# A change to a kernel

A Trainium2 kernel in raw Bass. Each change is traced through the code before it is run; then its result is given, and at the end why.

## The inputs

From the reference program:

~~~python
D_MODEL = 1024
BATCH = 1
SEQ = 256
DEPTH = 2
HEAD_DIM = 64
LRU_WIDTH = D_MODEL // 2
LRU_BLOCKS = LRU_WIDTH // HEAD_DIM
SB_HEADS = D_MODEL // 256
FOX_HEADS = D_MODEL // 256
SB_WIDTH = SB_HEADS * HEAD_DIM
FOX_WIDTH = FOX_HEADS * HEAD_DIM
D_MIX = LRU_WIDTH + SB_WIDTH + FOX_WIDTH
CONV_WIDTH = 4
LRU_C = 8.0
D_FF = 2816
Q_BLOCK = 128
N_SUB = 3
EPS = 1e-6
SPLIT_SIZES = (LRU_WIDTH, LRU_WIDTH,
               SB_WIDTH, SB_WIDTH, SB_WIDTH,
               FOX_WIDTH, FOX_WIDTH, FOX_WIDTH,
               FOX_HEADS)
N_IN = sum(SPLIT_SIZES)
SPLIT_POINTS = tuple(int(v) for v in np.cumsum(SPLIT_SIZES)[:-1])
CHUNK = 64
NEG_INF = -1e30
N_MIXERS = 4
GROUP_W = D_MODEL // N_MIXERS
D_MIX_2 = N_MIXERS * GROUP_W
POOL_WINDOWS = (2, 4, 8, 16)
N_POOL_GROUPS = len(POOL_WINDOWS)
POOL_GROUP = GROUP_W // N_POOL_GROUPS
CA_HEADS = GROUP_W // HEAD_DIM
CA_LEFT_CHUNKS = 8
CA_MAX_REL = 256
CA_REL_SIZE = CHUNK + CA_MAX_REL
SA_HEADS = GROUP_W // HEAD_DIM
def setup_inputs(seed=0):
    out = dict(first_inputs(seed))
    for name, value in second_inputs(seed + 1).items():
        if name != "x":
            out[name + "_2"] = value
    return out
def setup_inputs(seed=0):
    import zlib
    import numpy as np
    out = dict(_drawn_inputs(seed))
    spreads = {}
    factors = {'b_rgate': 8.0,
     'b_igate': 8.0,
     'g_mix_2': 3.311,
     'pool_scale_2': 4.66,
     'ca_rel_2': 2.877,
     'mla_g_cq_2': 8.0,
     'mla_g_ckv_2': 7.61,
     'g_group_2': 4.321,
     'g_ffn_2': 4.576}
    for name, (base, spread) in spreads.items():
        noise = np.random.default_rng([zlib.crc32(name.encode()), seed]).standard_normal(out[name].shape)
        drawn = base * np.exp(spread * noise) if base else spread * noise
        out[name] = jnp.asarray(drawn.astype(out[name].dtype))
    for name, factor in factors.items():
        out[name] = (out[name] * factor).astype(out[name].dtype)
    return out
~~~

## The kernel

This version passes the check below. Parts that the changes do not touch are left out, as marked.

~~~python
from contextlib import ExitStack
import numpy as np
import concourse.bass as bass
from concourse import mybir
F32 = mybir.dt.float32
F32R = mybir.dt.float32r
ALU = mybir.AluOpType
ACT = mybir.ActivationFunctionType
AX = mybir.AxisListType
D = 1024
S = 256
KD = 8
# ... lines 13 to 23 left out
    at, out = 0, {}
# ... lines 25 to 39 left out
VEC, NVEC = columns(VEC_SPEC)
SUBS = [("ffn", 0, 0), ("mix1", 0, 1), ("ffn", 0, 2), ("ffn", 1, 0), ("mix1", 1, 1), ("ffn", 1, 2),
# ... lines 42 to 55 left out
NADA = 120
FFN_AT = {n: j for j, n in enumerate(n for n in range(NSUB) if SUBS[n][0] == "ffn")}
ATT0 = {1: 0, 4: 2, 6: 4, 8: 10}
TR0 = {1: 0, 4: 3, 6: 6, 8: 15}
# ... lines 60 to 67 stand in the diff
def ada_halves(n, t):
    halves = range(2 * ADA_N[n])
    ticks = NF - 3 if n == NSUB - 1 else NTICK["ffn"] - 3
    return [half_panel(n, q) for q in halves if 3 + q * ticks // len(halves) == t]
def build(nc, A):
    ctx = ExitStack()
    with ctx:
        def sb(name, shape, dtype=F32):
            return ctx.enter_context(nc.sbuf_tensor(name, shape, dtype))
        def sem(name):
            return ctx.enter_context(nc.semaphore(name))
        PS = ctx.enter_context(nc.psum_tensor("PS", [128, 8, 512], F32))
# ... lines 80 to 88 left out
        SQ = sb("SQ", [128, KD, S])
# ... lines 90 to 93 left out
        VC = sb("VC", [128, NVEC])
        MOD = sb("MOD", [128, 240])
        AB = sb("AB", [128, 88])
        SM_ = sb("SMALL", [128, 188])
# ... lines 98 to 104 left out
        s_slot = [sem(f"s_slot{i}") for i in range(NSLOT)]
        s_const, s_const_rest, s_vec, s_xload = sem("s_const"), sem("s_const_rest"), sem("s_vec"), sem("s_xload")
        s_gates, s_mlaw, s_poolw = sem("s_gates"), sem("s_mlaw"), sem("s_poolw")
        s_toe_sa, s_toe_ca, s_out = sem("s_toe_sa"), sem("s_toe_ca"), sem("s_out")
        s_toe_hi, s_toe_lo = sem("s_toe_hi"), sem("s_toe_lo")
        s_hi, s_lo, s_half = sem("s_hi"), sem("s_lo"), sem("s_half")
        s_cload, s_cspread, s_cb, s_mod, s_modh = (sem("s_" + k) for k in ("cload", "cspread", "cb", "mod", "modh"))
        s_astep, s_dstep = sem("s_astep"), sem("s_dstep")
        s_xr, s_xg, s_xgl, s_fss, s_frs, s_fa, s_fd = (sem("s_" + k) for k in ("xr", "xg", "xgl", "fss", "frs", "fa", "fd"))
        s_cc, s_mod0, s_ab0 = (sem("s_" + k) for k in ("cc", "mod0", "ab0"))
        s_xt, s_x0, s_sq, s_ss, s_r = sem("s_xt"), sem("s_x0"), sem("s_sq"), sem("s_ss"), sem("s_r")
        s_xn, s_hh, s_hl = sem("s_xn"), sem("s_hh"), sem("s_hl")
        s_ab, s_yh, s_yl, s_psum, s_free, s_early = (sem("s_" + k) for k in ("ab", "yh", "yl", "psum", "free", "early"))
        s_pstep, s_lamr = sem("s_pstep"), sem("s_lamr")
        s_silu, s_glu, s_ah, s_al = sem("s_silu"), sem("s_glu"), sem("s_ah"), sem("s_al")
        s_op, s_x = sem("s_op"), sem("s_x")
        s_lam, s_lame, s_wfa, s_exact = sem("s_lam"), sem("s_lame"), sem("s_wfa"), sem("s_exact")
        s_prep, s_wfh, s_zero1, s_zero2 = sem("s_prep"), sem("s_wfh"), sem("s_zero1"), sem("s_zero2")
        s_proj = sem("s_proj")
        s_asc, s_amx, s_aex = sem("s_asc"), sem("s_amx"), sem("s_aex")
        s_atr, s_apt, s_apv = sem("s_atr"), sem("s_apt"), sem("s_apv")
        s_gnsq, s_gnsum, s_gnss, s_gnr = sem("s_gnsq"), sem("s_gnsum"), sem("s_gnss"), sem("s_gnr")
        s_gny, s_gnh, s_gnl = sem("s_gny"), sem("s_gnh"), sem("s_gnl")
        s_u, s_gate, s_gelusq, s_gelup, s_gelu, s_sig, s_lrut, s_lrue = (sem("s_" + k) for k in (
            "u", "gate", "gelusq", "gelup", "gelu", "sig", "lrut", "lrue"))
        s_om, s_mult, s_ylru = sem("s_om"), sem("s_mult"), sem("s_ylru")
        s_wf, s_fabs, s_fln, s_F = sem("s_wf"), sem("s_fabs"), sem("s_fln"), sem("s_F")
        s_fxsq, s_fxss, s_fxr, s_fox = sem("s_fxsq"), sem("s_fxss"), sem("s_fxr"), sem("s_fox")
        s_z, s_zl, s_zs, s_zh, s_zr, s_cum, s_ze, s_spv, s_fsel = (sem("s_" + k) for k in (
            "z", "zl", "zs", "zh", "zr", "cum", "ze", "spv", "fsel"))
        s_tk, s_relu, s_wsum, s_sel = sem("s_tk"), sem("s_relu"), sem("s_wsum"), sem("s_sel")
        s_savt, s_sav, s_krp, s_gcq, s_msq, s_mss, s_mr, s_rq, s_mn, s_rope, s_qkr = (sem("s_" + k) for k in (
            "savt", "sav", "krp", "gcq", "msq", "mss", "mr", "rq", "mn", "rope", "qkr"))
        s_mq, s_mk, s_mv, s_mkv, s_mlamask = (sem("s_" + k) for k in ("mq", "mk", "mv", "mkv", "mlamask"))
# ... lines 139 to 144 stand in the diff
        def vec(name, i=0, n=1):
            return VC[:, VEC[name] + i:VEC[name] + i + n]
        ident, ones, bd, partner, causal = (const(n) for n in (
            "ident", "ones", "bd", "partner", "causal"))
        eps = const("eps")
        ident1 = identr[:, :].bitcast(F32)
        one = const("one")
        chunk_of = (const("chunk")[:, 128:256], const("chunk")[:, 0:256])
        def v3(ap, a):
            return ap.rearrange("p (a s) -> p a s", a=a)
# ... lines 155 to 217 left out
        SBV = v3(scr(512), 2)
        FXV = v3(scr(512), 2)
        PT = v3(scr(1536), 3)
        SBL = [v3(scr(768), 2) for _ in range(2)]
        Scratch.at = max(Scratch.at, 2 * NF * S + 1536)
# ... lines 223 to 239 left out
        Scratch.at = SCR_N - 512
        JK = scr(256)
        Scratch.at = 0
        scr(4096)
        YH = nc.alloc_sbuf_tensor_at("YH", [128, KD, S], F32R, offset=scr_at)
        YL = nc.alloc_sbuf_tensor_at("YL", [128, KD, S], F32R, offset=scr_at + 4 * KD * S)
# ... lines 246 to 270 left out
        Scratch.at = max(Scratch.at, 2 * NF * S + 1536)
# ... lines 272 to 283 left out
        OT = [SQ[:, 4 + i, :] for i in range(4)]
        XG = v3(SCR[:, 13000:15048], KD)
        OUT = SCR[:, 15200:17248].rearrange("p (t d) -> p t d", t=2)
        stat = [SM_[:, 32 + 16 * i:48 + 16 * i] for i in range(4)]
# ... lines 288 to 294 left out
        def softmax_of(t):
            return v3(P_SM[t], 4)
# ... lines 297 to 312 left out
        def ends_in(n, u):
            kt = depth_of(n)
# ... lines 315 to 328 left out
        def out_banks(n, r):
            return (((0, 1, 2, 3), (4, 5, 0, 1)) if SUBS[n][0] == "mix1" else ((0, 1), (2, 3, 0, 1)))[r]
        def out_bank2(n, r, c):
# ... lines 332 to 345 stand in the diff
            e.dma_start(VC[:, :], A["vecs"]).then_inc(s_vec, 16)
            e.dma_start(CN[:, FIRST:], A["consts"][:, FIRST:]).then_inc(s_const, 16)
            crow = A["crow"]
# ... lines 349 to 378 left out
        def _(e):
# ... lines 380 to 383 left out
            def table_rest(k, low, table, high):
                for h in range(4):
                    e.wait_ge(s_toe_hi, 4 * k + h + 1)
                    e.tensor_tensor(low[:, h, :], table[:, h, :], high[:, h, :].bitcast(F32), ALU.subtract).then_inc(s_toe_lo, 1)
# ... lines 388 to 392 left out
            def square_sums(m):
                for c in range(1, KD if m < NSUB else KD - 1):
# ... lines 395 to 397 left out
                    e.tensor_tensor(SQ[:, c, :], SQ[:, c - 1, :], SQ[:, c, :], ALU.add).then_inc(s_psum, 1)
            def softplus():
                z, x, s_, q_, p_ = SM_[:, 128:136], SM_[:, 136:144], SM_[:, 164:172], SM_[:, 172:180], SM_[:, 180:188]
                count = 0
                def step(ins):
                    nonlocal count
                    count += 1
                    ins.then_inc(s_pstep, 1)
                    e.wait_ge(s_pstep, count)
# ... lines 407 to 424 left out
            def forget_rests():
                for l in range(2):
                    e.wait_ge(s_wfa, l + 1)
                    e.tensor_tensor(WF[:, l, 32:64], vec(f"wf{l}", 0, 32), WF[:, l, 0:32].bitcast(F32), ALU.subtract).then_inc(s_wfh, 1)
            def wide_pools(n):
                l, cnt = SUBS[n][1], v3(const("cnt"), 2)
                count = 5 * l
                def step(ins):
                    nonlocal count
                    count += 1
                    ins.then_inc(s_pwide, 1)
                    e.wait_ge(s_pwide, count)
                e.wait_ge(s_zero2, 6)
                e.wait_ge(s_proj, PROJ0[n] + 7)
# ... lines 439 to 446 left out
                e.tensor_tensor(U2[:, 1, :], U2[:, 1, :], PU[:, 1, 16:272], ALU.subtract).then_inc(s_pmixg, 1)
            cleared = [(buf, 0.0) for buf in (QH, KH, SAK, PU, TSA)] + [(TCA, -BIG)]
            def remainders(n):
                j = FFN_AT[n]
                for f in range(NF):
                    e.wait_ge(s_ah, NF * j + f + 1)
                    e.tensor_tensor(AL[:, f, :], G6[:, 3 + f % 3, :], AH[:, f, :].bitcast(F32), ALU.subtract).then_inc(s_al, 1)
# ... lines 454 to 458 left out
            for n, (kind, l, _) in enumerate(SUBS):
                if n > 0:
                    e.wait_ge(s_xn, 8 * n + 1)
                if kind == "ffn":
                    remainders(n)
                if kind == "mix1":
# ... lines 465 to 470 stand in the diff
                    row = A[f"pscale{l}"]
                    e.dma_start(PSR, bass.AP(tensor=row.tensor, offset=row.offset, ap=[[0, 128], [1, 256]])).then_inc(s_poolw, 16)
                    wide_pools(n)
# ... lines 474 to 481 left out
                if n == 7:
                    e.wait_ge(s_asc, ATT0[6] + 6)
# ... lines 484 to 489 left out
        def _(e):
            def mm(out, lhsT, rhs, start=True, stop=True, skip=False):
                return e.matmul(out, lhsT, rhs, start=start, stop=stop, skip_group_check=skip)
# ... lines 493 to 629 left out
            def columns(n, u, b, freed, between=None):
                if freed:
                    e.wait_ge(s_proj, PROJ0[n] + freed)
# ... lines 633 to 636 left out
            def tokens(n, u, b, freed, between):
                e.wait_ge(s_proj, PROJ0[n] + freed)
# ... lines 639 to 655 left out
            def turned_out(n, o):
                e.wait_ge(s_od, o + 1)
                if tile_ahead(n, o) >= 0:
                    e.wait_ge(s_ol, tile_ahead(n, o) + 1)
                for c in range(2):
                    last = e.transpose(PS[:, turn_bank(n, o), 256 + 128 * c:384 + 128 * c], OT[o % 4][:, 128 * c:128 * c + 128], ident1)
                last.then_inc(s_ot, 1)
            def out_round(n, r, between):
                ks, hr = ROUNDS[SUBS[n][0]][r], down_half(n) + r * len(ROUNDS[SUBS[n][0]][0])
                m8 = 8 * MIX_AT[n]
                for c in range(KD):
# ... lines 667 to 673 left out
                    if r == 0 and c == (6 if SUBS[n][0] == "mix1" else 7):
                        narrow(out, YH[:, ks[0], :])
                    for j, k in enumerate(ks):
                        i = len(ks) * c + j
                        h = hr + i // 8
                        wh, wl = (v3(w, KD) for w in half_of(h))
                        if i % 8 == 0:
# ... lines 681 to 686 stand in the diff
                        mm(out, wh[:, i % 8, :], YL[:, k, :], start=False, stop=False)
                        if i % 8 == 0:
                            e.wait_ge(s_lo, h + 1)
                        last = mm(out, wl[:, i % 8, :], YH[:, k, :], start=False, stop=j == len(ks) - 1)
# ... lines 691 to 707 left out
            def out_proj(n, xh, xl, ready):
                kt = depth_of(n)
# ... lines 710 to 740 left out
            def ffn(n):
# ... lines 742 to 745 left out
                for f in range(BEGIN // 2 if n == 0 else 0, NF):
                    if f >= 5:
                        e.wait_ge(s_glu, NF * j + f - 4)
                    for part in range(2):
# ... lines 750 to 752 left out
                        elif n > 0 and f < 2:
                            early(n, 2 * f + part, 2 + 2 * f + part)
                        else:
                            cols(2 * (UNIT0[n] + f) + part, n, PS[:, up_bank(f), 256 * part:256 * part + 256],
                                 n > 0 and f == 2 and part == 0, part == 0 and f in paced)
# ... lines 758 to 764 stand in the diff
                        e.wait_ge(s_proj, p0 + 2)
                    e.wait_ge(s_u, 4 * l + i + 1)
                    w = SW1.rearrange("p (g i n) -> p g i n", g=2, i=4)
# ... lines 768 to 783 left out
                def fox_score(t):
                    s3 = score_bank(n, (2, 4)[t], t)
                    per = 4 // (t + 1)
                    for h in range(0, 4, per):
                        mm(s3[:, h:h + per, 128 * t:128 * t + 128], identr[:, :],
                           causalr[:, :].rearrange("p (o k) -> p o k", o=1).to_broadcast([128, per, 128]), start=True, stop=False, skip=True)
                    for h in range(4):
# ... lines 791 to 815 stand in the diff
                        rows = slice(64 * j, 64 * j + 64)
                        mm(PS[:, 2 + 2 * p + j, 0:256], SBK[rows, p, 0:128], SBQ[rows, p, :], start=True, stop=False, skip=True)
                    for j in range(2):
                        rows = slice(64 * j, 64 * j + 64)
                        mm(PS[:, 2 + 2 * p + j, 256:384], SBK[rows, p, 128:256], SBQ[rows, p, 128:256],
                           start=False, stop=False, skip=True).then_inc(s_z, 1)
                def stick_sums(p):
                    e.wait_ge(s_zr, 2 * l + p + 1)
                    for h in (2 * p, 2 * p + 1):
                        c = PS[:, 2 + h, 0:384]
                        for part in (SBH[p], SBR[p]):
                            mm(c, ntrir[:, :], part[:, h % 2, :], start=False, stop=False, skip=True)
                        for part in (SBH[p], SBR[p]):
                            mm(c[:, 128:256], nonesr[:, :], part[:, h % 2, 256:384], start=False, stop=False, skip=True)
                        last = mm(v3(c, 3)[:, 0:3:2, :], identr[:, :],
# ... lines 831 to 852 stand in the diff
                columns(n, 2, 0, 0)
                columns(n, 3, 1, 0, lambda: (gate(0), gate(1), forget(range(4))))
                columns(n, 4, 0, 3, lambda: (gate(2), gate(3), forget(range(4, KD))))
# ... lines 856 to 862 left out
                e.wait_ge(s_sig, 4 * l + 4)
                fox_score(0)
                fox_score(1)
# ... lines 866 to 882 stand in the diff
                l = SUBS[n][1]
                h0 = 2 * UNIT0[n]
                a0, r0, p0, o0 = ATT0[n], TR0[n], PROJ0[n], OUT0[n]
                def latent(u, b, freed):
                    e.wait_ge(s_proj, p0 + freed)
# ... lines 888 to 931 left out
                def latent_sums():
# ... lines 933 to 936 left out
                    mm(PS[:, 6, 0:256], ones, MSQ[:, 2, :]).then_inc(s_mss, 1)
# ... lines 938 to 947 left out
                def scores_free(a):
                    if a > a0:
                        e.wait_ge(s_aex, a)
# ... lines 951 to 1107 left out
        def _(e):
            count = {"step": 0, "half": 0}
            def step(ins):
                count["step"] += 1
                ins.then_inc(s_astep, 1)
                e.wait_ge(s_astep, count["step"])
            def lnexp():
                e.preload_act_table_set(LNEXP)
            def hi_half(i):
                u = i // 2
                if u >= len(units):
                    return
                w = units[u][1]
                e.wait_ge(*landed(("half", i, 0)))
                if i >= EXTRA:
                    e.wait_ge(s_half, (i % NSPLIT if i < EXTRA + NSPLIT else i - NSPLIT) + 1)
                e.activation(half_of(i)[0], slot_of(("half", i, 0))[:, 0:w], ACT.Copy).then_inc(s_hi, 1)
            def hi(u):
                hi_half(2 * u)
                hi_half(2 * u + 1)
# ... lines 1128 to 1150 left out
            def renewed(n, c):
# ... lines 1152 to 1162 left out
                if n + 1 == NSUB and c < KD - 1:
                    e.activation(XG[:, c, :], X[:, c, :], ACT.Copy, scale=vec("gfinal", c)).then_inc(s_xg, 1)
            def down(n):
                for u in range(NTICK[SUBS[n][0]])[-depth_of(n) // 2:]:
# ... lines 1167 to 1170 left out
                    if n == 5 and u in (NF + 2, NF + 3):
                        e.wait_ge(s_toe_sa, 32)
                        for h in (0, 1) if u == NF + 2 else (2, 3):
                            e.activation(TSH[:, h, :], TSA[:, h, :], ACT.Copy).then_inc(s_toe_hi, 1)
                    if n in (5, 7) and u in (NF + 4, NF + 5):
                        e.wait_ge(s_toe_ca, 32 if n == 5 else 64)
                        for h in (0, 1) if u == NF + 4 else (2, 3):
                            e.activation(TCH[:, h, :], TCA[:, h, :], ACT.Copy).then_inc(s_toe_hi, 1)
            def ffn(n):
                j = FFN_AT[n]
                def rounded(f):
                    e.wait_ge(s_glu, NF * j + f + 1)
                    e.activation(AH[:, f, :], G6[:, 3 + f % 3, :], ACT.Copy).then_inc(s_ah, 1)
# ... lines 1184 to 1215 left out
                for f in range(2 if n > 0 else 6, NF):
# ... lines 1217 to 1223 left out
                    if n == 0 and f == 16:
                        e.wait_ge(s_const_rest, 16)
                        for exact, k in ((identr, "ident"), (causalr, "causal"), (sbposr, "sbpos"), (revr, "rev"), (ntrir, "ntri"), (nonesr, "nones")):
                            e.activation(exact[:, :], const(k), ACT.Copy).then_inc(s_exact, 1)
# ... lines 1228 to 1242 left out
            def tile_scale(n, o):
                ss, rs = SM_[:, 112 + o % 2:113 + o % 2], SM_[:, 114 + o % 2:115 + o % 2]
                e.wait_ge(s_o, o + 1)
                step(e.activation(JK, OT[o % 4], ACT.Square, accum_out=ss))
                step(e.activation(ss, ss, ACT.Ln, bias=eps, scale=1.0 / 256))
                e.activation(rs, ss, ACT.Exp, scale=-0.5).then_inc(s_oss, 1)
            def tile_out(n, o):
                at, t = OTILES[SUBS[n][0]][o - OUT0[n]]
                e.wait_ge(s_ot, o + 1)
                for c in range(2):
                    last = e.activation(YH[:, at + c, 128 * t:128 * t + 128], PS[:, turn_bank(n, o), 256 + 128 * c:384 + 128 * c], ACT.Copy,
                                        scale=vec(gains_of(n), at + c))
                last.then_inc(s_oh, 1)
# ... lines 1256 to 1262 stand in the diff
                def gate_out(i):
                    e.wait_ge(s_gate, 4 * l + i + 1)
                    for g in range(2):
                        bias = VEC[f"br{l}"] + 4 * g + i
                        last = e.activation(G[:, i, g, :], PS[:, 2 + i, 256 * g:256 * g + 256], ACT.Sigmoid,
                                            bias=VC[:, bias:bias + 1], scale=1.0)
                    last.then_inc(s_sig, 1)
                def stick_logs(p):
# ... lines 1271 to 1274 left out
                    e.activation(l_, l_, ACT.Ln, bias=one, scale=1.0).then_inc(s_zl, 1)
                def stick_high(p):
                    e.wait_ge(s_zs, 2 * l + p + 1)
                    e.activation(SBH[p][:, :, :], SBS[p], ACT.Copy).then_inc(s_zh, 1)
                def stick_weights(p):
                    e.wait_ge(s_cum, 2 * l + p + 1)
                    e.activation(SBL[p], PS[:, 2 + 2 * p:4 + 2 * p, 0:384], ACT.Exp).then_inc(s_ze, 1)
                def exponents(t):
                    p3, s3, st = softmax_of(t), score_bank(n, (2, 4)[t], t), stat[t]
                    e.wait_ge(s_amx, a0 + t + 1)
                    for h in range(4):
                        last = e.activation(p3[:, h, :], s3[:, h, :], ACT.Exp, bias=st[:, h:h + 1], scale=1.0,
                                            accum_out=st[:, 8 + h:9 + h])
                    last.then_inc(s_aex, 1)
# ... lines 1289 to 1294 stand in the diff
                shifted(n, 0, LX[:, 0:2, 3:259])
                hi_half(2 * u0 + 5)
                hi_half(2 * u0 + 6)
                shifted(n, 1, LX[:, 2:4, 3:259])
                hi_half(2 * u0 + 7)
# ... lines 1300 to 1306 left out
                e.wait_ge(s_proj, p0 + 4)
                e.activation(GT, LG, ACT.Square).then_inc(s_gelusq, 1)
# ... lines 1309 to 1325 left out
                e.activation(F1, F1, ACT.Ln, bias=one[0:4, :], scale=1.0).then_inc(s_fln, 1)
                projected(5, FXR[:, 2:4, :], 1)
                sq = v3(FSQ, 4)
                e.wait_ge(s_proj, p0 + 6)
                e.activation(sq, FXR, ACT.Square).then_inc(s_fxsq, 1)
# ... lines 1331 to 1333 left out
                e.activation(TT, TT, ACT.Exp, scale=0.5).then_inc(s_mult, 1)
                e.wait_ge(s_fxss, l + 1)
                for b in range(2):
                    half = sq[:, 2 * b:2 * b + 2, :]
                    step(e.activation(half, pair(6 + b), ACT.Ln, bias=eps, scale=1.0 / 64))
                    e.activation(half, half, ACT.Exp, scale=-0.5).then_inc(s_fxr, 1)
                projected(6, SBQ, 0, 0.125)
                hi(u0 + 8)
                hi(u0 + 9)
                e.wait_ge(s_half, h0 + 16)
                e.activation(SBK, pair(1), ACT.Copy).then_inc(s_proj, 1)
# ... lines 1345 to 1355 stand in the diff
                step(e.activation(GT[:, 0, :], PS[:, 7, 0:256], ACT.Ln, bias=eps, scale=1.0 / 512))
                e.activation(GT[:, 0, :], GT[:, 0, :], ACT.Exp, scale=-0.5).then_inc(s_gnr, 1)
                by_keys(2)
                stick_logs(1)
                for k in range(4):
                    e.wait_ge(s_gny, 4 * l + k + 1)
                    e.activation(YH[:, k, :], LG[:, k, :], ACT.Copy).then_inc(s_gnh, 1)
# ... lines 1363 to 1380 stand in the diff
                    if c in (2, 3):
                        hi_half(2 * u0 + 26 + c)
                hi_half(2 * u0 + 30)
            def mixer2(n):
                l = SUBS[n][1]
                u0, h0 = UNIT0[n], 2 * UNIT0[n]
                a0, r0, p0, o0 = ATT0[n], TR0[n], PROJ0[n], OUT0[n]
                def landed_in(u):
                    e.wait_ge(s_half, h0 + 2 * u + 2)
                def projected(u, out, b, scale=1.0):
                    landed_in(u)
                    e.activation(out, pair(b), ACT.Copy, scale=scale).then_inc(s_proj, 1)
# ... lines 1393 to 1403 left out
                def exponents2(a, t, scale, turns):
                    p3, s3, s4, st = softmax2_of(a, t), score_bank(n, 2, t), score_pair(2, t), stat[a % 2]
                    at = 4 if a < a0 + 2 else 0
                    e.wait_ge(s_amx, a + 1)
                    e.wait_ge(s_atr, turns)
# ... lines 1409 to 1412 left out
                    last.then_inc(s_aex, 1)
                def by_keys(r, kt, tiles):
                    e.wait_ge(s_atr, r + 1)
                    e.wait_ge(s_apv, tiles)
                    e.activation(PT2[:, kt, :], PS[:, 4 + r % 2, :], ACT.Copy).then_inc(s_apt, 1)
# ... lines 1418 to 1430 left out
                e.activation(SAK[64:128, :], PS[0:64, 0, 0:256], ACT.Copy).then_inc(s_proj, 1)
# ... lines 1432 to 1436 left out
                e.activation(MSQ[:, 0:2, :], pair(1), ACT.Square).then_inc(s_proj, 1)
# ... lines 1438 to 1440 left out
                e.activation(IW, v3(PS[:, 7, 0:256], 2)[:, :, 64:72], ACT.Copy, scale=float(8 ** -0.5 * 64 ** -0.5)).then_inc(s_sav, 1)
                hi(u0 + 5)
                landed_in(4)
                e.activation(MSQ[:, 2, :], PS[:, 0, 0:256], ACT.Square).then_inc(s_msq, 1)
                e.activation(CKV, PS[:, 0, 0:256], ACT.Copy).then_inc(s_proj, 1)
# ... lines 1446 to 1454 left out
                e.activation(rq, rq, ACT.Exp, scale=-0.5).then_inc(s_rq, 1)
                e.activation(MSQ[:, 3, :], MSQ[:, 3, :], ACT.Exp, scale=-0.5).then_inc(s_mr, 1)
# ... lines 1457 to 1460 left out
                e.activation(MV, pair(7), ACT.Copy).then_inc(s_mkv, 1)
# ... lines 1462 to 1591 left out
        def _(e):
            count = {"step": 0}
            def step(ins):
                count["step"] += 1
                ins.then_inc(s_dstep, 1)
                e.wait_ge(s_dstep, count["step"])
            def ts(out, a, s1, s2, op0, op1):
                return e.tensor_scalar(out, a, s1, s2, op0) if s2 is None else e.tensor_scalar(out, a, s1, s2, op0, op1)
            def tt(out, a, b, op):
                return e.tensor_tensor(out, a, b, op)
            def stt(out, a, s, b, op0, op1):
                return e.scalar_tensor_tensor(out=out, in0=a, scalar=s, in1=b, op0=op0, op1=op1)
            def lo_half(i):
                u = i // 2
                if u >= len(units):
                    return
                w = units[u][1]
                wh, wl = half_of(i)
                e.wait_ge(s_hi, i + 1)
                tt(wl, slot_of(("half", i, 0))[:, 0:w], wh.bitcast(F32), ALU.subtract).then_inc(s_lo, 1)
# ... lines 1612 to 1614 left out
            def ada_half(i, j):
# ... lines 1616 to 1618 left out
                bias = vec(f"bada{i // 36}", 2 * (i % 36) + j) if i < 72 else vec(f"bmod{(i - 72) // 24}", 2 * ((i - 72) % 24) + j)
# ... lines 1620 to 1623 left out
            def share(n, q):
                if q < 2 * ADA_N[n]:
                    ada_half(*half_panel(n, q))
# ... lines 1627 to 1671 left out
            def down(n):
# ... lines 1673 to 1675 left out
                for t in range(first, NTICK[kind]):
                    if t > NF:
                        lo(UNIT0[n] + t + 1)
                    for c in ends_in(n, t - first):
                        residual(n, c)
                        if n == NSUB - 1 and c == KD - 1:
                            e.wait_ge(s_x, 8 * NSUB)
                            ts(XG[:, c, :], X[:, c, :], vec("gfinal", c), None, ALU.mult, None).then_inc(s_xgl, 1)
# ... lines 1684 to 1733 left out
            def unit_rows(n, o):
                e.wait_ge(s_oss, o + 1)
                ts(OT[o % 4], OT[o % 4], SM_[:, 114 + o % 2:115 + o % 2], None, ALU.mult, None).then_inc(s_od, 1)
            def tile_rest(n, o):
                at, t = OTILES[SUBS[n][0]][o - OUT0[n]]
                q = slice(128 * t, 128 * t + 128)
                e.wait_ge(s_oh, o + 1)
                for c in range(2):
                    last = stt(YL[:, at + c, q], PS[:, turn_bank(n, o), 256 + 128 * c:384 + 128 * c], vec(gains_of(n), at + c),
                               YH[:, at + c, q].bitcast(F32), ALU.mult, ALU.subtract)
                last.then_inc(s_ol, 1)
            def partial(n, c):
                e.wait_ge(*summed2(n, 0, c))
                stt(X[:, c, :], out_bank2(n, 0, c), MOD[:, 24 * n + 16 + c:24 * n + 17 + c], X[:, c, :], ALU.mult,
                    ALU.add).then_inc(s_xp, 1)
            def renewal(n):
# ... lines 1750 to 1752 left out
                for c in range(KD):
                    e.wait_ge(*summed2(n, 1, c))
                    stt(X[:, c, :], out_bank2(n, 1, c), MOD[:, 24 * n + 16 + c:24 * n + 17 + c], X[:, c, :], ALU.mult,
                        ALU.add).then_inc(s_x, 1)
# ... lines 1757 to 1765 left out
                if SUBS[n][0] == "mix1":
                    lo_half(2 * u0 + 28)
                lo_half(2 * u0 + 29)
# ... lines 1769 to 1775 stand in the diff
                    e.wait_ge(s_proj, p0 + i // 2 + 1)
                    step(ts(U[:, i, :], LX[:, i, 3:259], VC[:, cw + 12 + i:cw + 13 + i], VC[:, cbv + i:cbv + i + 1],
                            ALU.mult, ALU.add))
                    for j in (2, 1):
                        step(stt(U[:, i, :], LX[:, i, j:j + 256], VC[:, cw + 4 * j + i:cw + 4 * j + i + 1], U[:, i, :],
                                 ALU.mult, ALU.add))
                    stt(U[:, i, :], LX[:, i, 0:256], VC[:, cw + i:cw + i + 1], U[:, i, :], ALU.mult, ALU.add).then_inc(s_u, 1)
                def head_norms():
                    sq = v3(FSQ, 4)
                    for dst, c, g in ((FQ, 0, SM_[:, 156 + l:157 + l]), (FK, 2, vec(f"gqk{l}", 1))):
                        e.wait_ge(s_fxr, 2 * l + 1 + c // 2)
                        for par in range(2):
                            a = slice(64 * par, 64 * par + 64)
                            last = stt(dst[0:64, par:4:2, :], FXR[a, c:c + 2, :], g[a, :], sq[a, c:c + 2, :], ALU.mult, ALU.mult)
                    last.then_inc(s_fox, 1)
# ... lines 1791 to 1806 stand in the diff
                    step(stt(s_, PS[:, 2 + 2 * p:4 + 2 * p, 0:384], 0.0, SBL[p], ALU.max, ALU.add))
                    for h in range(2):
                        diag = v3(s_[:, h, :], 3)[:, 0:3:2, :]
                        last = tt(diag, diag, const("sb01").rearrange("p (o k) -> p o k", o=1).to_broadcast([128, 2, 128]), ALU.mult)
                    last.then_inc(s_zs, 1)
                def stick_rest(p):
                    e.wait_ge(s_zh, 2 * l + p + 1)
                    tt(SBR[p][:, :, :], SBS[p], SBH[p][:, :, :].bitcast(F32), ALU.subtract).then_inc(s_zr, 1)
# ... lines 1815 to 1831 left out
                tt(GT, GT, LG, ALU.mult).then_inc(s_gelup, 1)
# ... lines 1833 to 1838 left out
                stt(F1, F0, -1.0, F0, ALU.mult, ALU.max).then_inc(s_fabs, 1)
# ... lines 1840 to 1843 left out
                stt(TT, q, 1.0, TT, ALU.add, ALU.mult).then_inc(s_om, 1)
# ... lines 1845 to 1851 left out
                lo(u0 + 7)
                head_norms()
                lo(u0 + 8)
                maxima(0)
# ... lines 1856 to 1863 stand in the diff
                e.wait_ge(s_gelu, l + 1)
                tt(LG, U, GT, ALU.mult).then_inc(s_ylru, 1)
                stick_softplus(0)
                e.wait_ge(s_gnsq, l + 1)
                step(tt(GT[:, 0:2, :], GT[:, 0:2, :], GT[:, 2:4, :], ALU.add))
                tt(GT[:, 0, :], GT[:, 0, :], GT[:, 1, :], ALU.add).then_inc(s_gnsum, 1)
                lo(u0 + 10)
                stick_rest(0)
# ... lines 1872 to 1909 stand in the diff
                renewal(n)
            def mixer2(n):
                l = SUBS[n][1]
                u0 = UNIT0[n]
                a0, r0, p0, o0 = ATT0[n], TR0[n], PROJ0[n], OUT0[n]
# ... lines 1915 to 1935 left out
                def selected(t):
# ... lines 1937 to 1939 left out
                    ts(WKR[t][:, :], wk, BIG, -BIG, ALU.mult, ALU.add).then_inc(s_sel, 1)
                def key_turn():
                    cos, sin = const("cos"), const("sin")
                    k1, k2 = ROT[64:96, 0:256], ROT[64:96, 256:512]
                    e.wait_ge(s_proj, p0 + 3)
# ... lines 1945 to 1947 left out
                    tt(KH[64:96, :, :], k1.rearrange("p (o s) -> p o s", o=1).to_broadcast([32, 4, 256]),
                       k2.rearrange("p (o s) -> p o s", o=1).to_broadcast([32, 4, 256]), ALU.add).then_inc(s_qkr, 1)
# ... lines 1950 to 1959 left out
                def latent_norm():
                    e.wait_ge(s_mr, l + 1)
                    stt(CKV, CKV, vec(f"gckv{l}"), MSQ[:, 3, :], ALU.mult, ALU.mult).then_inc(s_mn, 1)
                def maxima2(a, t, scaled=False):
                    st = stat[a % 2]
# ... lines 1965 to 1977 left out
                def inverses(a):
                    st = stat[a % 2]
                    e.wait_ge(s_aex, a + 1)
# ... lines 1981 to 1984 left out
                def values_out(a, o):
                    st = stat[a % 2]
                    e.wait_ge(s_apv, a + 1)
                    tile_free(o)
                    tt(v3(OT[o % 4], 4), v3(PS[:, 6, 0:256], 4),
                       st[:, 12:16].rearrange("p (h o) -> p h o", o=1).to_broadcast([128, 4, 64]), ALU.mult).then_inc(s_o, 1)
                def pooled(t, o):
                    e.wait_ge(s_poolmm, 2 * l + t + 1)
                    tile_free(o)
                    tt(OT[o % 4], PS[:, 6, 0:256], PSR, ALU.mult).then_inc(s_o, 1)
                def narrow_pools():
                    cnt = v3(const("cnt"), 2)
                    e.wait_ge(s_zero2, 6)
                    e.wait_ge(s_proj, p0 + 7)
# ... lines 1999 to 2261 left out
        part, at = {}, 0
# ... lines 2263 to 2311 left out
~~~

## The check

Each version is built for the chip and then run in the instruction-level simulator with its race detector on. The run must end, and the outputs must be finite and agree with the reference within bounds. A version can fail by a data race, a semaphore race, a deadlock, NaN or inf, wrong values, a read of memory that it has not written, or a refusal by the build. The simulator fills memory that was never written with NaN and refuses most reads of bytes that still belong to an earlier tile.

## Change 1, to the kernel above

~~~diff
--- before.py
+++ after.py
@@ -60,8 +60,9 @@
 MIX_AT = {1: 0, 4: 1, 6: 2, 8: 3}
 PROJ0 = {1: 0, 4: 10, 6: 20, 8: 30}
 ROUNDS = {"mix1": ((0, 1, 2, 3), (6, 7, 4, 5)), "mix2": ((6, 7, 0, 1), (4, 5, 2, 3))}
-OTILES = {"mix1": ((6, 0), (6, 1), (4, 0), (4, 1)), "mix2": ((6, 0), (0, 0), (6, 1), (0, 1), (4, 0), (4, 1), (2, 0), (2, 1))}
-OUT0 = {1: 0, 4: 4, 6: 8, 8: 16}
+OTILES = {"mix2": ((6, 0), (0, 0), (6, 1), (0, 1), (4, 0), (4, 1), (2, 0), (2, 1))}
+BRANCH_AT = (6, 4)
+OUT0 = {6: 0, 8: 8}
 SHARE_AT = {"mix1": (21, 21, 21, 23), "mix2": (21, 22, 23, 23)}
 def half_panel(n, q):
     return FIRST_ADA + sum(ADA_N[:n]) + q // 2, q % 2
@@ -139,6 +140,8 @@
         s_pmix, s_pmixg, s_pwide, s_poolmm = sem("s_pmix"), sem("s_pmixg"), sem("s_pwide"), sem("s_poolmm")
         s_o, s_oss, s_od, s_ot, s_oh, s_ol = (sem("s_" + k) for k in ("o", "oss", "od", "ot", "oh", "ol"))
         s_op2, s_xp = sem("s_op2"), sem("s_xp")
+        s_pn, s_inv = sem("s_pn"), sem("s_inv")
+        s_bsq, s_badd, s_bss, s_br, s_by, s_bh, s_bl = (sem("s_" + k) for k in ("bsq", "badd", "bss", "br", "by", "bh", "bl"))
         def const(name, n=None, rows=128):
             n = n or dict(CONST_SPEC)[name]
             return CN[0:rows, CONST[name]:CONST[name] + n]
@@ -332,14 +335,20 @@
             banks = out_banks(n, r)
             return PS[:, banks[c % len(banks)], 0:256]
         def turn_bank(n, o):
-            o -= OUT0[n]
-            return 6 + o % 2 if SUBS[n][0] == "mix1" else (7, 7, 7, 7, 7, 7, 4, 5)[o]
+            return (7, 7, 7, 7, 7, 7, 4, 5)[o - OUT0[n]]
         def tile_ahead(n, o):
             return max([b for b in range(OUT0[n], o) if turn_bank(n, b) == turn_bank(n, o)], default=-1)
         def up_bank(f):
             return 2 + f if f < 2 else (7, 0, 1, 2, 3)[(f - 2) % 5]
         def gains_of(n):
             return f"gmix{SUBS[n][1]}" if SUBS[n][0] == "mix1" else f"ggroup{SUBS[n][1]}"
+        def branch_out(i):
+            return v3(PS[:, 6 + i, :], 2)
+        def branch_sums(i):
+            return PS[:, 7 - i, 0:256]
+        squares, root = SQ[:, 2:4, :], SQ[:, 3, :]
+        def branch_unit(i):
+            return SQ[:, 4 + 2 * i:6 + 2 * i, :]
         block = ctx.enter_context(nc.Block())
         @block.sync
         def _(e):
@@ -465,6 +474,10 @@
                     e.dma_start(SW1[:, :], A[f"gates{l}"]).then_inc(s_gates, 16)
                     e.wait_ge(s_lrut, l + 1)
                     e.tensor_tensor(GT, GT, LG, ALU.mult).then_inc(s_gelu, 1)
+                    for t in range(2):
+                        e.wait_ge(s_inv, 2 * l + t + 1)
+                        inverse = stat[t][:, 12:16].rearrange("p (h o) -> p h o", o=1).to_broadcast([128, 4, 128 * (t + 1)])
+                        e.tensor_tensor(softmax_of(t), softmax_of(t), inverse, ALU.mult).then_inc(s_pn, 1)
                 if kind == "mix2":
                     e.dma_start(SW2[:, 0:1536], A[f"mla{l}"]).then_inc(s_mlaw, 16)
                     e.dma_start(SW2[:, 1536:1792], A[f"poolw{l}"]).then_inc(s_poolw, 16)
@@ -681,6 +694,8 @@
                             e.wait_ge(s_hi, h + 1)
                         if c == 0 and SUBS[n][0] == "mix1" and k < 4:
                             e.wait_ge(s_gnl, 4 * SUBS[n][1] + k + 1)
+                        elif c == 0 and SUBS[n][0] == "mix1":
+                            e.wait_ge(s_bl, 2 * SUBS[n][1] + BRANCH_AT.index(k - k % 2) + 1)
                         elif c == 0:
                             e.wait_ge(s_ol, tile_ready(n, k))
                         mm(out, wh[:, i % 8, :], YH[:, k, :], start=j == 0, stop=False)
@@ -758,7 +773,7 @@
                 out_proj(n, lambda k: AH[:, k, :], lambda k: AL[:, k, :], lambda k: e.wait_ge(s_al, NF * j + k + 1))
             def mixer1(n):
                 l = SUBS[n][1]
-                a0, r0, p0, o0 = ATT0[n], TR0[n], PROJ0[n], OUT0[n]
+                a0, r0, p0 = ATT0[n], TR0[n], PROJ0[n]
                 def gate(i):
                     if i == 0:
                         e.wait_ge(s_gates, 16 * (l + 1))
@@ -791,25 +806,33 @@
                         last = mm(s3[:, h, :], FQ[0:100, h, 128 * t:128 * t + 128], FK[0:100, h, 0:128 * (t + 1)],
                                   start=False, stop=True, skip=True)
                     last.then_inc(s_asc, 1)
-                def fox_turn(t):
-                    e.wait_ge(s_aex, a0 + t + 1)
-                    for kt in range(t + 1):
-                        r = t + kt
-                        if r == 2:
-                            e.wait_ge(s_apt, r0 + 1)
-                        for h in range(4):
-                            last = e.transpose(PS[:, 6 + r % 2, 128 * h:128 * h + 128], softmax_of(t)[:, h, 128 * kt:128 * kt + 128], ident1)
-                        last.then_inc(s_atr, 1)
+                def fox_turn(t, kt):
+                    e.wait_ge(s_pn, 2 * l + t + 1)
+                    r = t + kt
+                    if r == 2:
+                        e.wait_ge(s_apt, r0 + 1)
+                    for h in range(4):
+                        last = e.transpose(PS[:, 6 + r % 2, 128 * h:128 * h + 128], softmax_of(t)[:, h, 128 * kt:128 * kt + 128], ident1)
+                    last.then_inc(s_atr, 1)
+                def by_channels(i, p, values, early_keys, late_keys):
+                    out = branch_out(i)[:, p, :]
+                    for j in range(2):
+                        mm(v3(out[64 * j:64 * j + 64, :], 2), values(0, 2 * p + j), early_keys(j), start=True, stop=False, skip=True)
+                    for j in range(2):
+                        last = mm(out[64 * j:64 * j + 64, 128:256], values(1, 2 * p + j), late_keys(j), start=False, stop=True, skip=True)
+                    return last
                 def fox_values():
                     e.wait_ge(s_apt, r0 + 3)
                     e.wait_ge(s_proj, p0 + 9)
                     e.wait_ge(s_gnr, l + 1)
-                    for t in range(2):
-                        for h in range(4):
-                            for kt in range(t + 1):
-                                last = mm(PS[:, 6 + t, 64 * h:64 * h + 64], PT[:, t + kt, 128 * h:128 * h + 128],
-                                          FXV[:, kt, 64 * h:64 * h + 64], start=kt == 0, stop=kt == t)
-                        last.then_inc(s_apv, 1)
+                    for p in range(2):
+                        last = by_channels(0, p, lambda kt, h: FXV[:, kt, 64 * h:64 * h + 64],
+                                           lambda j: PT[:, 0:2, 256 * p + 128 * j:256 * p + 128 * j + 128],
+                                           lambda j: PT[:, 2, 256 * p + 128 * j:256 * p + 128 * j + 128])
+                    last.then_inc(s_apv, 1)
+                def branch_squares(i):
+                    e.wait_ge(s_badd, 2 * l + i + 1)
+                    mm(branch_sums(i), ones, squares[:, 0, :]).then_inc(s_bss, 1)
                 def stick_scores(p):
                     e.wait_ge(s_aex, a0 + p + 1)
                     for j in range(2):
@@ -831,22 +854,23 @@
                                   sbposr[:, :].rearrange("p (o k) -> p o k", o=1).to_broadcast([128, 2, 128]),
                                   start=False, stop=True, skip=True)
                     last.then_inc(s_cum, 1)
-                def stick_values(t):
+                def stick_values():
                     e.wait_ge(s_ze, 2 * l + 2)
                     e.wait_ge(s_proj, p0 + 10)
-                    for h in range(4):
-                        for kt in range(t + 1):
-                            q = 128 * (t + kt)
-                            last = mm(PS[:, 4 + t, 64 * h:64 * h + 64], SBL[h // 2][:, h % 2, q:q + 128], SBV[:, kt, 64 * h:64 * h + 64],
-                                      start=kt == 0, stop=kt == t)
+                    e.wait_ge(s_br, 2 * l + 1)
+                    for p in range(2):
+                        last = by_channels(1, p, lambda kt, h: SBV[:, kt, 64 * h:64 * h + 64],
+                                           lambda j: v3(SBL[p][:, j, 0:256], 2), lambda j: SBL[p][:, j, 256:384])
                     last.then_inc(s_spv, 1)
                 def recurrence_sums():
                     e.wait_ge(s_apt, r0 + 2)
                     e.wait_ge(s_gnsum, l + 1)
                     mm(PS[:, 7, 0:256], ones, GT[:, 0, :]).then_inc(s_gnss, 1)
                 def beside_sbv():
-                    fox_turn(1)
+                    fox_turn(0, 0)
+                    fox_turn(1, 0)
                     stick_scores(1)
+                    fox_turn(1, 1)
                     recurrence_sums()
                 for p in range(4):
                     early(n, p, 2 + p)
@@ -866,17 +890,15 @@
                 def beside_fxv():
                     e.wait_ge(s_proj, p0 + 8)
                     stick_scores(0)
-                    fox_turn(0)
                 tokens(n, 8, 0, 7, beside_fxv)
                 tokens(n, 9, 1, 8, beside_sbv)
                 stick_sums(0)
                 fox_values()
                 out_round(n, 0, {
                     0: (lambda: e.wait_ge(s_proj, p0 + 10),),
-                    1: (lambda: stick_sums(1), lambda: turned_out(n, o0), lambda: turned_out(n, o0 + 1), lambda: e.wait_ge(s_ze, 2 * l + 1)),
-                    2: (lambda: stick_values(0), lambda: stick_values(1)),
-                    5: (lambda: turned_out(n, o0 + 2), lambda: turned_out(n, o0 + 3)),
-                    7: (lambda: e.wait_ge(s_o, o0 + 4),),
+                    1: (lambda: stick_sums(1), lambda: branch_squares(0), lambda: e.wait_ge(s_ze, 2 * l + 1)),
+                    2: (stick_values,),
+                    4: (lambda: branch_squares(1),),
                 })
                 out_round(n, 1, {})
             def mixer2(n):
@@ -1256,7 +1278,7 @@
             def mixer1(n):
                 l = SUBS[n][1]
                 u0, h0 = UNIT0[n], 2 * UNIT0[n]
-                a0, r0, p0, o0 = ATT0[n], TR0[n], PROJ0[n], OUT0[n]
+                a0, r0, p0 = ATT0[n], TR0[n], PROJ0[n]
                 def projected(u, out, b, scale=1.0):
                     e.wait_ge(s_half, h0 + 2 * u + 2)
                     e.activation(out, pair(b), ACT.Copy, scale=scale).then_inc(s_proj, 1)
@@ -1289,6 +1311,17 @@
                 def by_keys(r):
                     e.wait_ge(s_atr, r0 + r + 1)
                     e.activation(PT[:, r, :], PS[:, 6 + r % 2, :], ACT.Copy).then_inc(s_apt, 1)
+                def branch_squared(i):
+                    e.wait_ge(*((s_spv, l + 1) if i else (s_apv, l + 1)))
+                    e.activation(squares, branch_out(i), ACT.Square).then_inc(s_bsq, 1)
+                def branch_root(i):
+                    e.wait_ge(s_bss, 2 * l + i + 1)
+                    step(e.activation(root, branch_sums(i), ACT.Ln, bias=eps, scale=1.0 / 256))
+                    e.activation(root, root, ACT.Exp, scale=-0.5).then_inc(s_br, 1)
+                def branch_high(i):
+                    e.wait_ge(s_by, 2 * l + i + 1)
+                    at = BRANCH_AT[i]
+                    e.activation(YH[:, at:at + 2, :], branch_unit(i), ACT.Copy).then_inc(s_bh, 1)
                 F1 = FT[0:4, 1, :]
                 hi_half(2 * u0 + 4)
                 normalised(n)
@@ -1345,11 +1378,11 @@
                 exponents(0)
                 exponents(1)
                 stick_logs(0)
-                by_keys(0)
                 projected(8, FXV, 0)
                 e.wait_ge(s_ylru, l + 1)
                 e.activation(GT, LG, ACT.Square).then_inc(s_gnsq, 1)
                 hi(u0 + 10)
+                by_keys(0)
                 by_keys(1)
                 stick_high(0)
                 e.wait_ge(s_gnss, l + 1)
@@ -1363,18 +1396,17 @@
                 stick_weights(0)
                 projected(9, SBV, 1)
                 stick_high(1)
-                tile_scale(n, o0)
-                tile_scale(n, o0 + 1)
+                branch_squared(0)
                 stick_weights(1)
-                hi(u0 + 11)
-                tile_out(n, o0)
-                tile_out(n, o0 + 1)
-                tile_scale(n, o0 + 2)
-                tile_scale(n, o0 + 3)
+                branch_root(0)
+                hi_half(2 * u0 + 22)
+                branch_high(0)
+                branch_squared(1)
+                hi_half(2 * u0 + 23)
+                branch_root(1)
                 hi_half(2 * u0 + 24)
-                tile_out(n, o0 + 2)
+                branch_high(1)
                 hi_half(2 * u0 + 25)
-                tile_out(n, o0 + 3)
                 hi(u0 + 13)
                 for c in range(KD):
                     renewed(n, c)
@@ -1769,7 +1801,7 @@
             def mixer1(n):
                 l = SUBS[n][1]
                 u0 = UNIT0[n]
-                a0, r0, p0, o0 = ATT0[n], TR0[n], PROJ0[n], OUT0[n]
+                a0, p0 = ATT0[n], PROJ0[n]
                 cw, cbv = VEC[f"convw{l}"], VEC[f"convb{l}"]
                 F0, F1 = FT[0:4, 0, :], FT[0:4, 1, :]
                 def conv(i):
@@ -1791,16 +1823,22 @@
                 def maxima(t):
                     e.wait_ge(s_asc, a0 + t + 1)
                     e.tensor_reduce(stat[t][:, 0:4], score_bank(n, (2, 4)[t], t), AX.X, ALU.max, negate=True).then_inc(s_amx, 1)
-                def fox_tile(t):
+                def inverse(t):
                     st = stat[t]
                     e.wait_ge(s_aex, a0 + t + 1)
-                    step(e.reciprocal(st[:, 12:16], st[:, 8:12]))
-                    e.wait_ge(s_apv, a0 + t + 1)
-                    tt(v3(OT[t], 4), v3(PS[:, 6 + t, 0:256], 4),
-                       st[:, 12:16].rearrange("p (h o) -> p h o", o=1).to_broadcast([128, 4, 64]), ALU.mult).then_inc(s_o, 1)
-                def stick_tile(t):
-                    e.wait_ge(s_spv, 2 * l + t + 1)
-                    e.tensor_copy(OT[2 + t], PS[:, 4 + t, 0:256]).then_inc(s_o, 1)
+                    e.reciprocal(st[:, 12:16], st[:, 8:12]).then_inc(s_inv, 1)
+                def branch_sum(i):
+                    e.wait_ge(s_bsq, 2 * l + i + 1)
+                    tt(squares[:, 0, :], squares[:, 0, :], squares[:, 1, :], ALU.add).then_inc(s_badd, 1)
+                def branch_units(i):
+                    e.wait_ge(s_br, 2 * l + i + 1)
+                    for c in range(2):
+                        last = stt(branch_unit(i)[:, c, :], branch_out(i)[:, c, :], vec(gains_of(n), BRANCH_AT[i] + c), root, ALU.mult, ALU.mult)
+                    last.then_inc(s_by, 1)
+                def branch_rest(i):
+                    e.wait_ge(s_bh, 2 * l + i + 1)
+                    at = BRANCH_AT[i]
+                    tt(YL[:, at:at + 2, :], branch_unit(i), YH[:, at:at + 2, :].bitcast(F32), ALU.subtract).then_inc(s_bl, 1)
                 def stick_softplus(p):
                     s_ = SBS[p]
                     e.wait_ge(s_zl, 2 * l + p + 1)
@@ -1856,8 +1894,10 @@
                 lo_half(2 * u0 + 18)
                 maxima(1)
                 lo_half(2 * u0 + 19)
+                inverse(0)
                 e.wait_ge(s_mult, l + 1)
                 step(tt(TT, TT, U, ALU.mult))
+                inverse(1)
                 for i in range(3):
                     e.tensor_tensor_scan(U[:, i, :], AA[:, i, :], TT[:, i, :], 0.0, ALU.mult, ALU.add)
                 step(e.tensor_tensor_scan(U[:, 3, :], AA[:, 3, :], TT[:, 3, :], 0.0, ALU.mult, ALU.add))
@@ -1872,38 +1912,32 @@
                 e.wait_ge(s_gnr, l + 1)
                 for k in range(4):
                     stt(LG[:, k, :], LG[:, k, :], vec(f"gmix{l}", k), GT[:, 0, :], ALU.mult, ALU.mult).then_inc(s_gny, 1)
-                share(n, 0)
                 stick_softplus(1)
                 for k in range(4):
                     e.wait_ge(s_gnh, 4 * l + k + 1)
                     tt(YL[:, k, :], LG[:, k, :], YH[:, k, :].bitcast(F32), ALU.subtract).then_inc(s_gnl, 1)
-                fox_tile(0)
-                fox_tile(1)
                 stick_rest(1)
-                unit_rows(n, o0)
-                unit_rows(n, o0 + 1)
+                branch_sum(0)
+                share(n, 0)
                 share(n, 1)
                 share(n, 2)
-                lo_half(2 * u0 + 22)
                 gates(n)
                 partial(n, 0)
+                branch_units(0)
+                lo_half(2 * u0 + 22)
                 partial(n, 1)
+                branch_sum(1)
+                branch_rest(0)
                 lo_half(2 * u0 + 23)
-                stick_tile(0)
-                stick_tile(1)
                 partial(n, 2)
-                tile_rest(n, o0)
-                tile_rest(n, o0 + 1)
-                unit_rows(n, o0 + 2)
-                unit_rows(n, o0 + 3)
+                partial(n, 3)
+                branch_units(1)
+                lo_half(2 * u0 + 24)
+                branch_rest(1)
+                partial(n, 4)
+                lo_half(2 * u0 + 25)
                 share(n, 3)
-                partial(n, 3)
-                lo_half(2 * u0 + 24)
-                partial(n, 4)
-                tile_rest(n, o0 + 2)
                 partial(n, 5)
-                tile_rest(n, o0 + 3)
-                lo_half(2 * u0 + 25)
                 partial(n, 6)
                 partial(n, 7)
                 gains(n + 1)
~~~

### Trace

1. Hunks, in order.
   - `OTILES` loses "mix1", `BRANCH_AT = (6, 4)` appears, and `OUT0` becomes {6: 0, 8: 8}.
   - New semaphores are s_pn, s_inv, s_bsq, s_badd, s_bss, s_br, s_by, s_bh, s_bl.
   - `turn_bank` serves mix2 only. `branch_out(i)` is bank 6+i, `branch_sums(i)` is bank 7-i columns 0:256, `squares` is SQ[2:4], `root` is SQ[3], and `branch_unit(i)` is SQ[4+2i:6+2i].
   - The queue that loads SW1 gains two multiplies on `softmax_of(t)`.
   - `out_round` waits on s_bl for k of 4 and above in mix1.
   - PE: `fox_turn(t, kt)`, `by_channels`, a new `fox_values`, `branch_squares`, a single `stick_values`, and new hooks.
   - Scalar: `branch_squared`, `branch_root`, `branch_high`, and `by_keys(0)` moved later.
   - Vector: `inverse`, `branch_sum`, `branch_units`, `branch_rest`, with shares and partials reordered.

2. Are the normalised weights ready for the transposes? `inverse(t)` waits s_aex a0+t+1 and increments s_inv. The multiply waits s_inv 2l+t+1 and increments s_pn, and `fox_turn` waits s_pn 2l+t+1. For l=0 the values are 1 and 2; for l=1 they are 3 and 4. The operands are SBUF, [128,4,128(t+1)], and each partition stays on its own row, so no Pool core reads another core's partitions. The chain from exponent to transpose is complete.

3. Does the new position of `inverse` or `by_keys(0)` close a cycle? Vector reaches `inverse(0)` after `maxima(1)`, and scalar's `exponents(0)` and `exponents(1)` need s_amx from those two maxima only. Scalar's s_ylru wait comes after both exponents. s_gelu is raised on the third queue before its s_inv waits. PE's `fox_turn(1, 1)` waits s_apt r0+1 from `by_keys(0)`, now behind `hi(u0 + 10)`. The old `recurrence_sums` at the same PE point already needed `by_keys(1)`, itself behind `hi(u0 + 10)`, so no further slot is demanded. No cycle forms here.

4. Does `fox_values` compute the same product? PT rows 0, 1, 2 hold (t0,kt0), (t1,kt0), (t1,kt1). For p=0, j=0, the start=True matmul takes FXV kt 0 head 0 against PT[:, 0:2, 0:128] and writes bank 6, partitions 0:64, columns 0:256. For j=1 it writes partitions 64:128, which are other quadrants. The late matmuls add kt 1 to columns 128:256. For p=1 the columns are 256:512 and the moving slices start at 256 and 384. Its start=True clears the bits of the whole bank on its quadrants, as the Trainium skill's PSUM page says, but the p=0 sums are finished and their data stays. Heads 2p+j at partitions 64j match the old transposed layout.

5. Banks 6 and 7. `fox_values` waits s_apt r0+3, so all three `by_keys` reads are over, and s_gnr, so bank 7's recurrence sums have been read. `branch_squares(0)` then writes bank 7. `stick_values` overwrites bank 7 after s_br 2l+1, which follows the Ln that reads it. `branch_squares(1)` writes bank 6 where `branch_units(0)` read. That read raises s_by 2l+1, `branch_high(0)` waits for it, `branch_squared(1)` follows, then s_bsq, then s_badd 2l+2. The order is carried by semaphores throughout.

6. SQ. `branch_root` writes SQ[3] after s_bss, hence after `branch_sum` consumed squares[:, 1]. The second `branch_squared` follows `branch_high(0)`, hence `branch_units(0)`'s read of root. `branch_units` has one PSUM tensor and one SBUF tensor, which is legal on Vector.

7. The removed `e.wait_ge(s_o, o0 + 4)` guarded banks 4 and 5 before round 1. Those banks now end with `stick_weights(1)`, and `stick_values` waits s_ze 2l+2 ahead of round 1. For ks (6, 7, 4, 5), `BRANCH_AT.index(k - k % 2)` gives 0, 0, 1, 1, so the s_bl waits are 2l+1 and 2l+2, both raised by `branch_rest`.

8. Counts of semaphores that outlive mixer1. s_atr still rises 3 per mixer1 (TR0 0, 3, 6), s_aex 2, and s_asc is unchanged. s_spv goes from 2 to 1 per mixer, and its shown wait moves to l+1. s_o, s_oss, s_od, s_ot, s_oh and s_ol lose 4 per mixer1, and OUT0 drops by 8 for n=6 and n=8, which agrees.

9. What of s_apv? The old `last.then_inc(s_apv, 1)` stood inside `for t in range(2)`, two increments per mixer1. The new one stands after `for p in range(2)`, at loop level, so there is one per call. Mixer1's own wait, `(s_apv, l + 1)`, matches. After n=1 and n=4 the value is 2, where it was 4.

10. Do mixer2's waits know this? `values_out(a, o)` still reads `e.wait_ge(s_apv, a + 1)`, and `ATT0 = {1: 0, 4: 2, 6: 4, 8: 10}` is untouched. The same index appears in `inverses(a)` with `e.wait_ge(s_aex, a + 1)`, and s_aex does enter n=6 at 4, so a starts at 4 there. The first tile of n=6 needs s_apv 5. PE's increment for that tile brings 3. PE's mixer2 increments are left out, but no hunk changes them, and with the old entry value 4 one per tile meets a+1 exactly.

11. Could later tiles make up the difference? The six tiles of n=6 lift s_apv from 2 to 8, while a=9 asks for 10. Increments from n=8 would have to run ahead, but n=8's input needs the X that n=6's output renews, which needs a=9's tile. Vector stops in `values_out` at the latest there, probably at a=4, since every tile passes through PS bank 6. `by_keys(r, kt, tiles)` on scalar also waits on s_apv with its own count, and its arguments are left out.

12. Weighing. The mixer1 rewrite holds in the printed lines; its riskiest access, bank 6 reused by `branch_squares(1)`, is closed by `branch_high(0)`'s s_by wait. The s_apv shortfall of two is met at n=6 on every schedule, and a short count holds an engine back rather than releasing it early. The forecast is a hang in the first mixer2, with Vector waiting on s_apv for a value that is never reached.

Verdict before the run: it deadlocks (chance of passing: 5 in 100).

### Result

The version deadlocked.

~~~text
DeadlockException: Deadlock detected!
simulate(): machine quiescent with 30 timeline(s) still parked — deadlock:
  core 0 I-1129: parked on SemWait { wait: SyncWait { sync_type: semaphore, id: 121, ant_name: Some("s_lo"), wait_mode: sem_ge_imm, wait_value: Some(339), wait_reg: None }, receive_overhead_ns: 0 }
  core 0 I-11828: parked on SemWait { wait: SyncWait { sync_type: semaphore, id: 175, ant_name: Some("s_apt"), wait_mode: sem_ge_imm, wait_value: Some(7), wait_reg: None }, receive_overhead_ns: 29 }
  core 0 I-19183: parked on SemWait { wait: SyncWait { sync_type: semaphore, id: 176, ant_name: Some("s_apv"), wait_mode: sem_ge_imm, wait_value: Some(4), wait_reg: None }, receive_overhead_ns: 8 }
  core 0 I-1998: parked on SemWait { wait: SyncWait { sync_type: semaphore, id: 142, ant_name: Some("s_sq"), wait_mode: sem_ge_imm, wait_value: Some(50), wait_reg: None }, receive_overhead_ns: 35 }
  core 0 I-22644: parked on SemWait { wait: SyncWait { sync_type: semaphore, id: 176, ant_name: Some("s_apv"), wait_mode: sem_ge_imm, wait_value: Some(5), wait_reg: None }, receive_overhead_ns: 7 }
[cut]
~~~

## Trying a fix

Steps 9 and 10 found the fault: the parked s_apv waits for 4 and 5 face a count of 2, and s_apt 7 likely hangs behind the first. Restoring two increments per mixer1 serves every mixer2 index; the s_apv wait in `branch_squared` then needs `a0 + 2`.

~~~diff
--- before.py
+++ after.py
@@ -830,5 +830,5 @@
                                            lambda j: PT[:, 0:2, 256 * p + 128 * j:256 * p + 128 * j + 128],
                                            lambda j: PT[:, 2, 256 * p + 128 * j:256 * p + 128 * j + 128])
-                    last.then_inc(s_apv, 1)
+                        last.then_inc(s_apv, 1)
                 def branch_squares(i):
                     e.wait_ge(s_badd, 2 * l + i + 1)
@@ -1313,5 +1313,5 @@
                     e.activation(PT[:, r, :], PS[:, 6 + r % 2, :], ACT.Copy).then_inc(s_apt, 1)
                 def branch_squared(i):
-                    e.wait_ge(*((s_spv, l + 1) if i else (s_apv, l + 1)))
+                    e.wait_ge(*((s_spv, l + 1) if i else (s_apv, a0 + 2)))
                     e.activation(squares, branch_out(i), ACT.Square).then_inc(s_bsq, 1)
                 def branch_root(i):
~~~

Each mixer1 now raises s_apv by 2, so n=6 starts at 4 and n=8 at 10, as `ATT0` says. `branch_squared(0)` waits for 2 and then 4, so both halves of bank 6 are complete before it reads. Later increments follow on the same PE queue. Both mixer1 calls already ran; the remaining risk is reuse of SQ or the shifted `OUT0` in left-out mixer2 lines, which the hang could have hidden. Chance of passing: 86 in 100.

The patched version passed the check.

The run confirms that two s_apv increments per mixer1, with the wait on `a0 + 2`, remove the hang; no second fault showed (not run on a chip). The patch cures the fault and gives up nothing of the change: `branch_squared(0)` still waits for both halves of bank 6. The forecast's "n=8 at 10" rests on one increment per tile in left-out mixer2 lines. The two hunks were tested only together.

## Why change 1 failed

The rule comes from the code and the message: a `wait_ge` never passes when every increment that could bring the count to its value stands behind the wait. Before the change `last.then_inc(s_apv, 1)` stood inside `for t in range(2)`, so the total kept step with `ATT0`, whose indices the mixer2 waits use unchanged. The same waits would hold the chip's engines, which would hang (not run).

The trace in hindsight. Step 9 decided it, by recounting one increment per mixer1 call against two, and step 10 tied that total to `ATT0`.

Step 10 is likely false in "PE's increment for that tile brings 3". With s_apt parked at 7 and s_apv at 4, the scalar wait for 4 likely stands before that increment, and s_apv stays at 2.

Step 11 left `by_keys` open because its arguments are left out. The parked wait for s_apv 4 is likely there. Step 11's lift of s_apv "from 2 to 8" likely does not happen either, since with the PE likely held at s_apt 7 none of the six increments is reached. The parked s_apv 5 supports its "probably at a=4". Steps 2 to 7 found no fault in the mixer1 dataflow, and the patched version keeps that dataflow.

To carry over. When a rewrite moves an increment out of a loop or changes its trip count, total the semaphore over all earlier calls and compare that total with every unchanged wait on it in later stages, such as those with a fixed base like `ATT0`, not only with the local wait edited alongside it.
